# A change to a kernel

A Trainium2 kernel in raw Bass. Each change is traced through the code before it is run; then its result is given, and at the end why.

## The inputs

From the reference program:

~~~python
D_MODEL = 1024
BATCH = 1
SEQ = 2048
DEPTH = 1
DEC_BATCH = 1
DEC_SEQ = 32
PAST_LEN = 1024
CHUNK = 64
D_MIX = D_MODEL
ML_HEADS = 4
ML_DIM = 128
ML_WIDTH = ML_HEADS * ML_DIM
SB_HEADS = 8
SB_DIM = 64
SB_WIDTH = SB_HEADS * SB_DIM
Q_BLOCK = 128
D_FF = 2816
CONV_W = 3
EPS = 1e-6
SPLIT_SIZES = (ML_WIDTH, ML_WIDTH, ML_WIDTH, ML_WIDTH, ML_HEADS, ML_HEADS, SB_WIDTH, SB_WIDTH, SB_WIDTH)
D_IN = 4 * ML_WIDTH + 2 * ML_HEADS + 3 * SB_WIDTH
kernel_name = "hymba_mlstm_stickbreaking_convffn_step"
_drawn_inputs = setup_inputs
def setup_inputs(seed: int = 0) -> dict:
    key = jax.random.key(seed)
    ks = jax.random.split(key, 32)
    nrm = lambda k, shape: jax.random.normal(k, shape, jnp.float32)
    return {
        "x_prompt": nrm(ks[0], (BATCH, SEQ, D_MODEL)),
        "x_sample": nrm(ks[1], (DEC_BATCH, DEC_SEQ, D_MODEL)),
        "c_prompt": nrm(ks[2], (BATCH, D_MODEL)),
        "c_sample": nrm(ks[3], (DEC_BATCH, D_MODEL)),
        "state_mlstm_c": 0.1 * nrm(ks[4], (DEPTH, DEC_BATCH, ML_HEADS, ML_DIM, ML_DIM)),
        "state_mlstm_n": 0.5 * nrm(ks[5], (DEPTH, DEC_BATCH, ML_HEADS, ML_DIM)),
        "state_mlstm_m": 0.5 * nrm(ks[6], (DEPTH, DEC_BATCH, ML_HEADS)),
        "cache_sb_k": nrm(ks[7], (DEPTH, DEC_BATCH, PAST_LEN, SB_HEADS, SB_DIM)),
        "cache_sb_v": nrm(ks[8], (DEPTH, DEC_BATCH, PAST_LEN, SB_HEADS, SB_DIM)),
        "state_ffn_conv": nrm(ks[9], (DEPTH, DEC_BATCH, CONV_W - 1, 2 * D_FF)),
        "w_ada": 0.5 * D_MODEL ** -0.5 * nrm(ks[10], (DEPTH, D_MODEL, 6 * D_MODEL)),
        "b_ada": 0.01 * nrm(ks[11], (DEPTH, 6 * D_MODEL)),
        "norm1_w": 1.0 + 0.02 * nrm(ks[12], (DEPTH, D_MODEL)),
        "w_in": D_MODEL ** -0.5 * nrm(ks[13], (DEPTH, D_MODEL, D_IN)),
        "b_ig": 0.1 * nrm(ks[14], (DEPTH, ML_HEADS)),
        "b_fg": 3.0 + 0.5 * nrm(ks[15], (DEPTH, ML_HEADS)),
        "ml_norm_w": 1.0 + 0.02 * nrm(ks[16], (DEPTH, ML_HEADS, ML_DIM)),
        "sb_q_norm_w": 1.0 + 0.02 * nrm(ks[17], (DEPTH, SB_DIM)),
        "sb_k_norm_w": 1.0 + 0.02 * nrm(ks[18], (DEPTH, SB_DIM)),
        "sb_out_norm_w": 1.0 + 0.02 * nrm(ks[19], (DEPTH, SB_WIDTH)),
        "w_out": D_MIX ** -0.5 * nrm(ks[20], (DEPTH, D_MIX, D_MODEL)),
        "norm2_w": 1.0 + 0.02 * nrm(ks[21], (DEPTH, D_MODEL)),
        "w_up": D_MODEL ** -0.5 * nrm(ks[22], (DEPTH, D_MODEL, 2 * D_FF)),
        "w_conv": CONV_W ** -0.5 * nrm(ks[23], (DEPTH, CONV_W, 2 * D_FF)),
        "b_conv": 0.01 * nrm(ks[24], (DEPTH, 2 * D_FF)),
        "w_down": D_FF ** -0.5 * nrm(ks[25], (DEPTH, D_FF, D_MODEL)),
    }
def setup_inputs(seed=0):
    import zlib
    import numpy as np
    out = dict(_drawn_inputs(seed))
    spreads = {}
    factors = {'cache_sb_k': 4.362,
     'b_fg': 2.693,
     'ml_norm_w': 8.0,
     'sb_q_norm_w': 8.0,
     'sb_k_norm_w': 2.823,
     'sb_out_norm_w': 8.0,
     'norm2_w': 2.784,
     'b_conv': 8.0}
    for name, (base, spread) in spreads.items():
        noise = np.random.default_rng([zlib.crc32(name.encode()), seed]).standard_normal(out[name].shape)
        drawn = base * np.exp(spread * noise) if base else spread * noise
        out[name] = __import__('jax').numpy.asarray(drawn.astype(out[name].dtype))
    for name, factor in factors.items():
        out[name] = (out[name] * factor).astype(out[name].dtype)
    return out
~~~

## The kernel

This version passes the check below. Parts that the changes do not touch are left out, as marked.

~~~python
from contextlib import ExitStack
import numpy as np
import concourse.bass as bass
from concourse import mybir
F32 = mybir.dt.float32
F32R = mybir.dt.float32r
ACT = mybir.ActivationFunctionType
ALU = mybir.AluOpType
AX = mybir.AxisListType
P = 128
D = 1024
KD = D // P
SEQ, DEC, PAST = 2048, 32, 1024
NPT = SEQ // P
NT = NPT + 1
TOK = NT * P
MH, MD = 4, 128
SH, SD = 8, 64
W5 = 512
FF = 2816
NF = FF // P
# ... lines 22 to 32 left out
def at_least(eng, sem, value):
    if not (isinstance(value, int) and value <= 0):
        eng.wait_ge(sem, value)
def tok(t):
    return bass.ds(t * P, P)
class Kernel:
# ... lines 39 to 49 left out
    def sems(self, *names):
        return [self.sem(n) for n in names]
# ... lines 52 to 54 left out
def sbuf(nc, ctx, name, shape, dt=F32):
    return ctx.enter_context(nc.sbuf_tensor(name, shape, dt))
# ... lines 57 to 73 left out
def front(k, c, gc, dec):
# ... lines 75 to 80 left out
    NR, NW, NS, NB, NX = 2, 12, 3, 4, 3
# ... lines 82 to 84 left out
    last = NT - 1
    spans = [(n * W5, W5) for n in range(SEQ // W5)] + [(SEQ, P)]
    small_in, zero, sig_ready, silu_ready, mod_summed, rows_ready, mod_turned, mod_ready, lead, scale1 = k.sems(
# ... lines 88 to 91 left out
    squared, std1_ready, rstd1_ready, x_scaled, x_turned, act_part, dve_part, h_high, h_low = k.sems(
        "x_squared", "x_std", "x_rstd", "x_scaled", "x_turned", "h_act_part", "h_dve_part", "h_high", "h_low")
    raw_in = [k.sem(f"w_raw_loaded{n}") for n in range(NR)]
    w_high, w_low, w_used, summed, taken = k.sems("w_high", "w_low", "w_used", "projected", "psum_taken")
    stored = [k.sem(f"proj_stored{n}") for n in range(NS)]
    squares, reduced, std_ready, rstd_ready, scaled, weighted, q_scaled, turned, turn_taken = k.sems(
        "squares", "reduced", "std_ready", "rstd_ready", "scaled", "weighted", "q_weight_scaled", "qk_turned", "turn_taken")
    turn_low, low_stored = k.sems("turn_low", "low_stored")
    turn_stored = [k.sem("turn_stored0"), k.sem("turn_stored1")]
    wg_high, wg_low, gates_summed, gates_taken, pad_stored = k.sems(
        "wg_high", "wg_low", "gates_summed", "gates_taken", "pad_stored")
    gates_stored = [k.sem(f"gates_stored{n}") for n in range(3)]
    (rows_set, rows_in, biased, abs_ready, e_ready, l_ready, lf_ready, run_ready, ends_turned, ends_taken, joined, cut, ends_ready,
     before_ready, before_turned, before_taken, m_ready, u_ready, dl_ready, w_ready, diag_ready, w_turned, dec_summed, cols_taken,
     rows_stored, init_ready, m_kept, norms_in) = k.sems(
# ... lines 107 to 110 left out
    with ExitStack() as s:
# ... lines 112 to 117 left out
        ring = sbuf(nc, s, "pring", [P, KD, 2, W5], F32R)
# ... lines 119 to 155 left out
        end_a, end_b, end_m, before = (row[0:1, 0:HN].rearrange("o (h n) -> o h n", n=NT) for row in (FG, AB, LF, W1))
# ... lines 157 to 211 left out
        def _(act):
# ... lines 213 to 241 left out
            def take(n):
# ... lines 243 to 247 left out
                nc.scalar.activation(stage[:, n % NS], acc[:, n % NB],
                                     ACT.Sigmoid if ORDER[g] == 4 else ACT.Copy).then_inc(taken, 1)
# ... lines 250 to 318 left out
        def _(dve):
# ... lines 320 to 331 left out
            def gate_log():
# ... lines 333 to 335 left out
                v.tensor_scalar(IG, IG, gb[:, 0:1], None, ALU.add).then_inc(biased, 1)
                v.tensor_scalar(FG, FG, gb[:, 1:2], None, ALU.add).then_inc(biased, 1)
# ... lines 338 to 340 left out
                v.scalar_tensor_tensor(out=LF, in0=FG, scalar=0.0, in1=AB, op0=ALU.min, op1=ALU.subtract).then_inc(lf_ready, 1)
                dve.wait_ge(lf_ready, 1)
                v.tensor_tensor_scan(B, ones[:], LF, 0.0, ALU.mult, ALU.add).then_inc(run_ready, 1)
                v.tensor_tensor_scan(RUN, LF, IG, FAR, ALU.add, ALU.max).then_inc(run_ready, 1)
            def gate_ends():
# ... lines 346 to 350 left out
                v.tensor_tensor(before, end_b, init, ALU.add).then_inc(joined, 1)
                v.tensor_tensor(cut_b, cut_b, end_b, ALU.add).then_inc(cut, 1)
# ... lines 353 to 356 left out
                v.tensor_tensor_scan(flat(end_m), flat(cut_b), flat(end_a), 0.0, ALU.add, ALU.max).then_inc(ends_ready, 1)
# ... lines 358 to 362 left out
            def gate_rows():
# ... lines 364 to 366 left out
                v.scalar_tensor_tensor(out=M, in0=B, scalar=gcol[:, 0:1], in1=RUN, op0=ALU.add, op1=ALU.max).then_inc(m_ready, 1)
                v.tensor_tensor(G, IG, B, ALU.subtract).then_inc(u_ready, 1)
                dve.wait_ge(m_ready, 1)
                v.tensor_tensor(U, B, M, ALU.subtract).then_inc(u_ready, 1)
# ... lines 371 to 381 left out
            def turned_low(m):
                dve.wait_ge(turn_taken, m + 1)
                at_least(dve, low_stored, 16 * m)
                v.tensor_tensor(qL, pT, qH(m).bitcast(F32), ALU.subtract).then_inc(turn_low, 1)
            def norm(m):
# ... lines 387 to 392 left out
                v.tensor_reduce(nst[:, m % 2, 0], sq[:, m % 2].rearrange("p (h e) -> p h e", e=SD), AX.X,
                                ALU.add).then_inc(reduced, 1)
# ... lines 395 to 403 left out
            v.tensor_tensor(c["silu_c"][:], cT[:], sg[:], ALU.mult).then_inc(silu_ready, 1)
# ... lines 405 to 407 left out
            v.tensor_tensor(wgL[:], wg[:], wgH[:].bitcast(F32), ALU.subtract).then_inc(wg_low, 1)
            dve.wait_ge(small_in, 80)
            for n in range(4):
                dve.wait_ge(mod_summed, n + 1)
                at = slice(n * W5, (n + 1) * W5)
                v.tensor_tensor(rows[:, at], acc[0:2, n], bias[:, at], ALU.add).then_inc(rows_ready, 1)
            dve.wait_ge(mod_turned, 1)
            v.tensor_copy(c["mod"][:, 0:NMOD], acc[:, 0, 0:2 * NMOD].rearrange("p (j c) -> p j c", c=2)).then_inc(mod_ready, 1)
            dve.wait_ge(mod_ready, 1)
            v.tensor_scalar(c["A1"][:], c["mod"][:, KD:2 * KD, :], 1.0, None, ALU.add).then_inc(lead, 1)
# ... lines 418 to 446 left out
        def _(pool):
            g_ = nc.gpsimd
            def split_low(q):
                pool.wait_ge(w_high, q + 1)
                g_.tensor_tensor(weight(q, 1), raw[:, q % NR], weight(q, 0).bitcast(F32), ALU.subtract).then_inc(w_low, 1)
            def low(t):
                pool.wait_ge(h_high, t + 1)
                g_.tensor_tensor(hL[:, :, tok(t)], h_raw(t), hH[:, :, tok(t)].bitcast(F32), ALU.subtract).then_inc(h_low, 1)
# ... lines 455 to 531 left out
        def _(pe):
# ... lines 533 to 540 left out
            def modulate():
                pe.wait_ge(silu_ready, 1)
                for n in range(4):
# ... lines 544 to 547 left out
                    op.then_inc(mod_summed, 1)
# ... lines 549 to 551 left out
                op.then_inc(mod_turned, 1)
# ... lines 553 to 620 left out
def attention(k, c):
    nc, d = k.nc, k.d
    W4, NPB1 = 4, NPB + 1
    PROMPT, SAMPLE, KEYS, QUERIES = range(4)
# ... lines 625 to 629 left out
    heads[3] = [(SAMPLE, half, NPB, g) for half in range(2) for g in reversed(range(NPB // W4 + 1))] + heads[3]
# ... lines 631 to 639 left out
    before = lambda h: sum(items[n][0] == SAMPLE or items[n][1] < h for n in scored if items[n][0] != SAMPLE or h > 3)
    NZ, NX, RB, RS, RA, RC, RO = 3, 2, 4, 8, 4, 4, 8
# ... lines 642 to 644 left out
    (edge_set, nought_set, z_ready, pass_ready, stop_ready, left_ready, w_ready, turned, av_done, o_taken, past_k_in, past_v_in,
     sample_set, sample_stored) = k.sems(
# ... lines 647 to 650 left out
    with ExitStack() as s:
        Q = sbuf(nc, s, "aq", [P, 2, 2, SEQ], F32R)
        K = sbuf(nc, s, "ak", [P, 2, SEQ], F32R)
        V = sbuf(nc, s, "av", [P, 2, NPT, SD])
        B = sbuf(nc, s, "aB", [P, RB, W5])
        S = sbuf(nc, s, "aS", [P, RS, W5])
        C = sbuf(nc, s, "aC", [P, RC, SEQ + 1])
        A = sbuf(nc, s, "aA", [P, RA, W5])
        of = sbuf(nc, s, "aof", [P, RO, SD])
# ... lines 660 to 668 left out
        X = psum(nc, s, "a_x", [P, NX, W5])
        O = psum(nc, s, "a_out", [P, 2, W5])
# ... lines 671 to 688 left out
        def left(n):
            kind, a, i, g = items[n]
            at = SEQ - (i + 1) * P + W4 * g * P
            return C[:, row(n) % RC], at, at + width(n)
# ... lines 693 to 700 left out
        def _(sp):
            def load_part(h, at, sem):
                b = h % 2
                for dst, which, flip in ((K[:, b], 1, 0), (Q[:, b, 0], 0, 0), (Q[:, b, 1], 0, 1)):
                    for half in range(2):
                        sp.dma_start(dst[half * SD:(half + 1) * SD, at].bitcast(F32), d["qk_T"][which, half ^ flip, h, :, at]
                                     ).then_inc(sem, 16)
            def load(h):
                b = h % 2
                if h == 0:
                    load_part(h, slice(0, W5), first_in[0])
                else:
                    at_least(sp, z_ready, before(h - 1))
                    load_part(h, slice(0, SEQ), qk_in[b])
                    at_least(sp, av_done, before(h - 1))
                load_values(h)
                if h == 0:
                    for p in range(1, NPT // W4):
                        load_part(h, slice(p * W5, (p + 1) * W5), first_in[p])
# ... lines 720 to 755 left out
        def take(eng, copy, n):
# ... lines 757 to 760 left out
            elif kind == QUERIES:
                eng.wait_ge(sample_set, 3)
                for e in range(2):
                    rows = slice(e * SD, (e + 1) * SD)
# ... lines 765 to 773 left out
        def _(act):
# ... lines 775 to 782 left out
            def take_even(n):
                if n % 2 == 0:
                    take(act, lambda to, at: nc.scalar.activation(to, at, ACT.Copy), n)
# ... lines 786 to 790 left out
        def _(dve):
            v = nc.vector
            def passed(n, m):
# ... lines 794 to 798 left out
                v.tensor_tensor_scan(buf[:, a:b][:, ::-1], part(B, RB, n)[:, ::-1], nought[:, 0:width(n)],
                                     buf[:, b:b + 1], ALU.mult, ALU.add).then_inc(left_ready, 1)
# ... lines 801 to 822 left out
        def _(pool):
            nc.gpsimd.memset(C[:, :, SEQ:], 1.0).then_inc(edge_set, 1)
# ... lines 825 to 835 left out
        def _(pe):
            def z(n, m):
                kind, h, i, g = items[n]
                to = part(Z, NZ, n)
                span = slice(g * W5, g * W5 + width(n))
                if kind == PROMPT:
# ... lines 842 to 847 left out
                    for half in range(2):
                        mm = nc.tensor.matmul(to, Q[:, b, half, i * P:(i + 1) * P], K[:, b, span], start=(half == 0),
                                              stop=(half == 1), skip_group_check=True)
                else:
# ... lines 852 to 854 left out
                    for j in range(2):
                        mm = nc.tensor.matmul(to, qs[:, 2 * h + j], ks[:, 2 * h + j, span], start=(j == 0), stop=(j == 1),
                                              skip_group_check=True)
                if top(n):
                    far = c["far_r"][:] if kind == PROMPT else far_s[:].rearrange("p j t -> p (j t)")
                    mm = nc.tensor.matmul(to[:, width(n) - P:], far, c["ident_r"][:], start=False, stop=True,
                                          skip_group_check=True)
                mm.then_inc(z_ready, 1)
            def turn(n):
# ... lines 864 to 872 left out
                for j in range(parts):
                    mm = nc.tensor.transpose(X[:, n % NX, j * P:(j + 1) * P], src[:, j * P:(j + 1) * P], c["ident"][:])
                mm.then_inc(turned, 1)
            def av(n, m):
# ... lines 877 to 886 left out
                for j, b in enumerate(blocks(n)):
                    value = V[:, h % 2, b] if kind == PROMPT else vs[:, b, h * 4 * SD:(h + 1) * 4 * SD]
                    mm = nc.tensor.matmul(O[:, r % 2, 0:SD if kind == PROMPT else 4 * SD], weight[:, j * P:(j + 1) * P], value,
                                          start=(top(n) and j == 0), stop=(g == 0 and j == len(blocks(n)) - 1),
                                          skip_group_check=True)
                mm.then_inc(av_done, 1)
# ... lines 893 to 896 left out
def mlstm_output(k, c, gc, dec):
    nc, d = k.nc, k.d
    MA = MD + 1
# ... lines 900 to 902 left out
    (ones_ready, state_in, k_scaled, q_weighted, v_ready, vw_ready, turned, q_taken, k_taken, qw_taken, d_ready, s_ready,
     dm_ready, w_ready, sw_ready, num_ready, u_ready, decayed, c_ready, dn_ready, ab_ready, fl_ready, rd_ready, h_ready,
     c_stored) = k.sems(
        "ones_ready", "state_loaded", "k_scaled", "q_weighted", "v_ready", "v_weighted", "qk_turned", "q_taken", "k_taken",
        "qw_taken", "exponent_ready", "scores_ready", "exponent_masked", "weights_ready", "scores_weighted",
        "numerator_ready", "update_ready", "memory_decayed", "memory_ready", "den_ready", "den_abs", "den_floored",
        "den_inverse", "h_ready", "memory_stored")
# ... lines 910 to 917 stand in the diff
    x1_stored = [k.sem("x1_stored0"), k.sem("x1_stored1")]
    h2_stored = [k.sem("h2_stored0"), k.sem("h2_stored1")]
    (squared, root_ready, inverse_ready, x1_scaled, x1_turned, h2_act, h2_dve) = k.sems(
        "x1_squared", "x1_root", "x1_inverse", "x1_scaled", "x1_turned", "h2_act_part", "h2_dve_part")
    BY_ACT = 4
    (gate_in, rows_in, summed, std_ready, rstd_ready, normed, weighted, y_ready, y_turned,
     y_high, y_low, mix_ready, gated, x1_ready) = k.sems(
        "gate_loaded", "rows_loaded", "squares_summed", "std_ready", "rstd_ready",
        "normed", "weighted", "y_ready", "y_turned", "y_high", "y_low", "mix_ready", "gated", "x1_ready")
    with ExitStack() as s:
        with ExitStack() as over:
            wL_plain = sbuf(nc, over, "w_out_plain", [P, 2 * KD, W5])
# ... lines 930 to 938 left out
        with ExitStack() as over:
            yH = sbuf(nc, over, "eyH", [P, 2, KD, P], F32R)
            yL = sbuf(nc, over, "eyL", [P, 2, KD, P], F32R)
            gate = sbuf(nc, over, "egate", [P, 2, D])
            mix = sbuf(nc, over, "emix", [P, 2, D])
            res = sbuf(nc, over, "ex", [P, 2, D])
            xn = sbuf(nc, over, "exn", [P, 2, D])
            h2 = sbuf(nc, over, "eh2", [P, 2, KD, P])
# ... lines 947 to 953 stand in the diff
        RU = sbuf(nc, s, "mRU", [2, 2, MH, P])
        ks = sbuf(nc, s, "mks", [P, 2, MH, MD])
        qw = sbuf(nc, s, "mqw", [P, 2, MH, MD])
        VI = sbuf(nc, s, "mVI", [P, 2, MH, MA])
        VU = sbuf(nc, s, "mVU", [P, 2, MH, MA])
        T = sbuf(nc, s, "mT", [P, 2, 3, MH, P])
        DM = sbuf(nc, s, "mDM", [P, MH, P])
        WX = sbuf(nc, s, "mWX", [P, MH, P])
        SW = sbuf(nc, s, "mSW", [P, 2, MH, P])
# ... lines 963 to 968 stand in the diff
        pD = psum(nc, s, "mpD", [P, W5])
        pS = psum(nc, s, "mpS", [P, W5])
        block = s.enter_context(nc.Block())
        pairs = lambda ap: ap[:, :, 0:2 * MA].rearrange("p b (h e) -> p b h e", e=MA)
        heads = lambda ap: ap.rearrange("p (b h) e -> p b h e", b=2)
# ... lines 974 to 984 left out
        sample = lambda i: int(isinstance(i.t, int) and i.t == NPT)
        first = lambda i: isinstance(i.t, int) and i.t == 0
# ... lines 987 to 992 left out
        def _(sp):
# ... lines 994 to 1006 left out
            sp.dma_start(C[1][:], d["c_init"]).then_inc(state_in, 16)
            sp.dma_start(mod_rows[:], d["b_ada"][:, NMOD * P:].to_broadcast([2, NM * P])).then_inc(bias_in, 16)
            def body(t, u, r, first):
# ... lines 1010 to 1013 left out
                for n in range(3):
                    sp.dma_start(x[:, u, n].rearrange("p h e -> p (h e)"), d["proj_out"][n, tok(t), :]).then_inc(qkv_in[u], 16)
                sp.wait_ge(ones_ready, 2)
                sp.dma_start(LG[0:1, u], d["ug_d"][0:1, :, tok(t)]).then_inc(ug_in[u], 16)
# ... lines 1018 to 1024 stand in the diff
                                 d["w_out"].rearrange("(k p) n -> k p n", p=P)[bass.ds(r, 1), :, u * W5:(u + 1) * W5]
                                 .rearrange("o p n -> (o p) n")).then_inc(wo_in[u], 16)
            tiles(sp, body)
            sp.dma_start(wrow[:], d["y_norms"]).then_inc(rows_in, 16)
# ... lines 1029 to 1031 left out
            sp.wait_ge(mod_row, NPT)
            sp.dma_start(d["mods"], mod_rows[:]).then_inc(mod_stored, 16)
# ... lines 1034 to 1037 left out
            sp.wait_ge(mod_stored, 16)
            sp.wait_ge(mod_turned, 1)
# ... lines 1040 to 1043 left out
            for t in range(2):
                sp.dma_start(d["c_out"][t], C[t][:]).then_inc(c_stored, 16)
            for u in range(2):
                sp.wait_ge(stored[u], 16 * len(range(u, NT, 2)))
            sp.wait_ge(c_stored, 32)
            turns_of_four(sp, tile_slot)
        @block.gpsimd
        def _(pool):
            nc.gpsimd.memset(LG[:], 1.0).then_inc(ones_ready, 1)
# ... lines 1053 to 1059 stand in the diff
                    pool.wait_ge(wo_high, t + 1)
                    at = bass.ds(t, 1)
                    nc.gpsimd.tensor_tensor(halves(wL)[:, at], wL_plain[:, at], halves(wH)[:, at].bitcast(F32),
                                            ALU.subtract).then_inc(wo_low, 1)
            tiles(pool, body)
# ... lines 1065 to 1079 left out
        def _(act):
            def spread(i):
                act.wait_ge(y_in[i.j], 48 * i.q + 48)
                at_least(act, rstd_ready, i.t - 3)
                for h in range(MH + 1):
                    span = slice(h * MD, (h + 1) * MD) if h < MH else slice(W5, D)
                    op = nc.scalar.activation(sq[:, span], y[:, i.j, span], ACT.Square, accum_out=st[:, i.j, 0, h:h + 1])
# ... lines 1087 to 1091 left out
            def high(i):
                act.wait_ge(y_turned, i.t + 1)
                at_least(act, mix_ready, i.t - 1)
                nc.scalar.activation(yH[:, i.u], yT[:].rearrange("p (j e) -> p j e", e=P), ACT.Copy).then_inc(y_high, 1)
# ... lines 1096 to 1102 left out
            def scale_rows(i):
                act.wait_ge(inverse_ready, i.t + 1)
                at_least(act, x1_turned, i.t - 1)
                nc.scalar.activation(xn[:, i.u], mix[:, i.u], ACT.Copy, scale=xst[:, i.u, 2:3]).then_inc(x1_scaled, 1)
            def shift(i):
                act.wait_ge(x1_turned, i.t + 1)
                h2_free(act, i)
                for kk in range(BY_ACT):
                    by, add = modulated(i, kk)
                    op = nc.scalar.activation(h2[:, i.u, kk], xT[:, kk * P:(kk + 1) * P], ACT.Identity, bias=add, scale=by)
                op.then_inc(h2_act, 1)
            def tile_slot(i):
                if i.within(2):
                    high(i.ahead(2))
                squares(i)
                if i.within(3):
                    spread(i.ahead(3))
                scale_rows(i)
                if not first(i):
# ... lines 1122 to 1127 stand in the diff
                    act.wait_ge(turned, t - 1)
                    act.wait_ge(u_ready, t - 1)
                nc.scalar.activation(ks[:, u], x[:, u, 1], ACT.Copy, scale=MD ** -0.5).then_inc(k_scaled, 1)
                nc.scalar.activation(VI[:, u, :, 0:MD], x[:, u, 2], ACT.Copy).then_inc(v_ready, 1)
                act.wait_ge(turned, t + 1)
                nc.scalar.activation(T[:, u, 0], pT[:, 0].rearrange("p (h e) -> p h e", e=P), ACT.Copy).then_inc(q_taken, 1)
# ... lines 1134 to 1139 stand in the diff
                    nc.scalar.activation(halves(wH)[:, at], wL_plain[:, at], ACT.Copy).then_inc(wo_high, 1)
            tiles(act, body)
            for t in range(3):
                spread(Turn(t, t, 0))
            for t in range(2):
# ... lines 1145 to 1148 left out
        def _(dve):
# ... lines 1150 to 1163 left out
            def low(i):
                dve.wait_ge(y_high, i.t + 1)
                at_least(dve, mix_ready, i.t - 1)
                v.tensor_tensor(yL[:, i.u], yT[:].rearrange("p (j e) -> p j e", e=P), yH[:, i.u].bitcast(F32),
                                ALU.subtract).then_inc(y_low, 1)
            def gate_rows(i):
# ... lines 1170 to 1178 left out
                v.tensor_tensor(mix[:, i.u], mix[:, i.u], res[:, i.u], ALU.add).then_inc(x1_ready, 1)
# ... lines 1180 to 1191 left out
            def shift(i):
                dve.wait_ge(x1_turned, i.t + 1)
                h2_free(dve, i)
                for kk in range(BY_ACT, KD):
                    by, add = modulated(i, kk)
                    op = v.tensor_scalar(h2[:, i.u, kk], xT[:, kk * P:(kk + 1) * P], by, add, ALU.mult, ALU.add)
                op.then_inc(h2_dve, 1)
            def modulation():
                dve.wait_ge(mod_turned, 1)
                v.tensor_copy(c["mod"][:, 3 * KD:5 * KD], pm[:, 0:4 * KD].rearrange("p (j c) -> p j c", c=2)).then_inc(mod_ready, 1)
                dve.wait_ge(mod_ready, 1)
                v.tensor_scalar(c["A2"][:], c["mod"][:, 4 * KD:5 * KD, :], 1.0, None, ALU.add).then_inc(plus_one, 1)
                dve.wait_ge(plus_one, 1)
                v.tensor_tensor(c["A2"][:], c["A2"][:], c["norm2"][:].unsqueeze(2).to_broadcast([P, KD, 2]),
                                ALU.mult).then_inc(scale_ready, 1)
            gates = lambda t: gc[:, bass.ds(t, 1)].rearrange("p o q h -> p (o q) h")
            def prepare(chunk):
# ... lines 1209 to 1216 left out
                v.tensor_tensor(DM[:], pD[:].rearrange("p (h e) -> p h e", e=P),
                                c["farc"][:].unsqueeze(1).to_broadcast([P, MH, P]), ALU.add).then_inc(dm_ready, 1)
# ... lines 1219 to 1226 left out
            def memory(t):
                return C[1] if isinstance(t, int) and t == NPT else C[0]
            def decay(chunk):
# ... lines 1230 to 1232 left out
                if isinstance(t, int) and t == NPT:
# ... lines 1234 to 1236 left out
            def finish(chunk):
# ... lines 1238 to 1241 left out
                v.tensor_tensor(heads(state[:]), heads(state[:]), pairs(pT[:, 1:3]), ALU.add).then_inc(c_ready, 1)
# ... lines 1243 to 1249 left out
                dve.wait_ge(fl_ready, t + 1)
                v.reciprocal(dn[:, 3], dn[:, 2]).then_inc(rd_ready, 1)
                dve.wait_ge(rd_ready, t + 1)
                at_least(dve, stored[u], 16 * r)
                v.tensor_tensor(heads(H[:, u]), num[:, :, :, 0:MD],
# ... lines 1255 to 1263 stand in the diff
                    modulation_row(chunk[0] - 1)
                decay(chunk)
                weigh(nxt)
                finish(chunk)
# ... lines 1268 to 1271 left out
            dve.wait_ge(bias_in, 16)
# ... lines 1273 to 1281 left out
        def _(pe):
            t_ = nc.tensor
            def turn_y(i):
                pe.wait_ge(y_ready, 2 * i.t + 2)
                at_least(pe, y_low, i.t)
                for kk in range(KD):
                    mm = nc.tensor.transpose(yT[:, kk * P:(kk + 1) * P], y[:, i.j, kk * P:(kk + 1) * P],
                                             c["ident"][:])
                mm.then_inc(y_turned, 1)
            def tile_slot(i):
# ... lines 1292 to 1295 left out
                if isinstance(i.t, int) and i.t == 1:
                    pe.wait_ge(h_ready, NT)
                at_least(pe, gated, i.t - 1)
                for half in range(2):
                    cols = slice(half * W5, (half + 1) * W5)
                    for kk in range(KD):
                        for n, (a, w) in enumerate(((yH, wH), (yL, wH), (yH, wL))):
                            mm = nc.tensor.matmul(acc[:, i.u, cols], a[:, i.u, kk], w[:, kk, cols],
                                                  start=(kk == 0 and n == 0), stop=(kk == KD - 1 and n == 2))
                mm.then_inc(mix_ready, 1)
# ... lines 1306 to 1309 left out
            def turn_x1(i):
# ... lines 1311 to 1313 left out
                for kk in range(KD):
                    mm = nc.tensor.transpose(xT[:, kk * P:(kk + 1) * P], xn[:, i.u, kk * P:(kk + 1) * P], c["ident"][:])
                mm.then_inc(x1_turned, 1)
            def turn(chunk):
# ... lines 1318 to 1320 left out
                for h in range(MH):
                    mm = t_.matmul(pD[:, h * P:(h + 1) * P], LG[:, u, h], RU[:, u, h], start=(h == 0), stop=True,
                                   skip_group_check=True)
                mm.then_inc(d_ready, 1)
                pe.wait_ge(k_scaled, t + 1)
                pe.wait_ge(q_weighted, t + 1)
                at_least(pe, c_ready, t - 1)
                at_least(pe, q_taken, t)
                for n, src in enumerate((x[:, u, 0], qw[:, u], ks[:, u])):
                    for h in range(MH):
                        mm = t_.transpose(pT[:, n, h * P:(h + 1) * P], src[:, h], c["ident"][:])
# ... lines 1332 to 1343 stand in the diff
                pe.wait_ge(k_taken, t + 1)
                at_least(pe, sw_ready, t)
                for h in range(MH):
                    mm = t_.matmul(pS[:, h * P:(h + 1) * P], T[:, u, 2, h], T[:, u, 0, h], start=(h == 0), stop=True,
                                   skip_group_check=True)
                mm.then_inc(s_ready, 1)
            def numerator(chunk):
                t, u, r = chunk
                last = isinstance(t, int) and t == NPT
                state = C[1] if last else C[0]
# ... lines 1354 to 1357 left out
                elif isinstance(t, int) and t == 0:
                    pe.wait_ge(ones_ready, 4)
                at_least(pe, c_ready, t)
                for h in range(MH):
                    t_.matmul(pN[:, h // 2, (h % 2) * MA:(h % 2 + 1) * MA], T[:, u, 1, h], state[:, h],
                              start=(h % 2 == 0), stop=False, skip_group_check=True)
                pe.wait_ge(sw_ready, t + 1)
                for h in range(MH):
                    mm = t_.matmul(pN[:, h // 2, (h % 2) * MA:(h % 2 + 1) * MA], SW[:, u, h], VI[:, u, h],
                                   start=False, stop=True, skip_group_check=True)
                mm.then_inc(num_ready, 1)
            def update(chunk):
                t, u, r = chunk
                pe.wait_ge(vw_ready, t + 1)
                if not (isinstance(t, int) and t == NPT):
                    pe.wait_ge(qw_taken, t + 2)
                    pe.wait_ge(k_taken, t + 2)
                for h in range(MH):
                    mm = t_.matmul(pT[:, 1 + h // 2, (h % 2) * MA:(h % 2 + 1) * MA], ks[:, u, h], VU[:, u, h],
                                   start=(h % 2 == 0), stop=True, skip_group_check=True)
                mm.then_inc(u_ready, 1)
# ... lines 1379 to 1388 left out
            pe.wait_ge(mod_row, NPT)
            for j in range(2 * KD):
                at = (3 * KD - NMOD + j) * P
                mm = t_.transpose(pm[:, 2 * j:2 * j + 2], mod_rows[:, at:at + P], c["ident"][0:2, 0:2])
            mm.then_inc(mod_turned, 1)
# ... lines 1394 to 1396 left out
def ffn(k, c):
# ... lines 1398 to 1422 left out
    (h_high, h_low, w_high, w_low, up_done, up_taken, consts_in, zeroed, first_tap, second_tap, conv_done, silu_ready, act_ready,
     kept, turned, ends_taken, ends_stored, history_set, stored, early_stored) = k.sems(
# ... lines 1425 to 1428 left out
    first_act_in, gate_in, row_high, row_low, second_high, w_used, a_high, a_low, down_done, gated, y_ready = k.sems(
        "first_act_loaded", "gate_loaded", "w_down_high", "w_down_low", "second_w_high", "w_down_used", "act_high", "act_low",
        "down_done", "gated", "y_ready")
    with ExitStack() as s:
        with ExitStack() as over:
            freed = [sbuf(nc, over, f"dfreed{n}", [P, RANGE], F32R) for n in range(NV)]
        with ExitStack() as over:
            freed_plain = [sbuf(nc, over, f"dfreed_plain{n}", [P, RANGE]) for n in range(NV)]
        h = sbuf(nc, s, "fh", [P, NV, 2, KD, WT], F32R)
        with ExitStack() as over:
            rows18_plain = sbuf(nc, over, "drows18_plain", [P, 2, 2, W5])
        with ExitStack() as over:
            rows18 = sbuf(nc, over, "drows18", [P, 2, 2, W5], F32R)
            gate = sbuf(nc, over, "dgate", [P, 2, D])
            x = sbuf(nc, over, "dx", [P, 2, W5])
            y = sbuf(nc, over, "dy", [P, 2, W5])
# ... lines 1445 to 1447 left out
        with ExitStack() as over:
            third_plain = sbuf(nc, over, "dthird_plain", [P, TILE])
        with ExitStack() as over:
            third = sbuf(nc, over, "dthird", [P, TILE], F32R)
            ring5 = sbuf(nc, over, "dring", [P, 5, W5])
# ... lines 1453 to 1467 left out
        ring = [ring5[:, n] for n in range(5)] + [freed_plain[4][:, TILE + n * W5:TILE + (n + 1) * W5] for n in range(2)]
# ... lines 1469 to 1484 left out
        window = lambda w: slice(w * WT, (w + 1) * WT)
        def bank(q, w):
            return q % NV if isinstance(q, int) else w
# ... lines 1488 to 1494 left out
        def cols(n):
            return slice(n // NT * W5, (n // NT + 1) * W5)
# ... lines 1497 to 1580 left out
        def _(act):
            def split(i, j, after):
                act.wait_ge(raw_in[j], 16 * i + 16)
                at_least(act, up_done, after)
                nc.scalar.activation(wH[:, j], raw[:, j], ACT.Copy).then_inc(w_high, 1)
            def round_h(w):
                act.wait_ge(h_in[w], 16)
                nc.scalar.activation(hH[w], hL[w].bitcast(F32), ACT.Copy).then_inc(h_high, 1)
            def take_window(q, j, w):
                act.wait_ge(up_done, q + 1)
                at, end = w * WT, min((w + 1) * WT, SEQ)
                op = nc.scalar.activation(U[:, j, 2 + at:2 + end], acc[:, bank(q, w), 0:end - at], ACT.Copy)
                if end == SEQ:
                    op = nc.scalar.activation(U[:, j, S0:], acc[:, bank(q, w), SEQ - at:WT], ACT.Copy)
# ... lines 1595 to 1601 left out
            def silu(i, at=slice(0, SEQ + DEC)):
                nc.scalar.activation(V[:, 0, at], V[:, 0, at], ACT.Silu).then_inc(silu_ready, 1)
            def first_high(kks):
                for kk in kks:
# ... lines 1606 to 1608 left out
                    nc.scalar.activation(hi, row_plain(kk), ACT.Copy).then_inc(row_high, 1)
            def high(n, kks=slice(0, NF)):
# ... lines 1611 to 1615 left out
                nc.scalar.activation(at[:, 0, kks, 0:w], acts_plain[n % 3][:, 1, kks, 0:w], ACT.Copy).then_inc(a_high, 1)
# ... lines 1617 to 1636 left out
            for q, (w, j) in enumerate(last_pair()):
# ... lines 1638 to 1645 left out
                if (w, j) == (3, 0):
                    high(0, slice(0, LAST))
                if (w, j) == (3, 1):
                    first_high((21,))
                    act.wait_ge(conv_done, 2 * LAST + 1)
                    silu(LAST, slice(0, EARLY * P))
                if (w, j) == (4, 0):
                    first_high(range(12, 18))
            high(0, slice(LAST, NF))
# ... lines 1655 to 1658 left out
            for kk in range(NF):
# ... lines 1660 to 1664 left out
                nc.scalar.activation(row(kk)[0], ring[kk % NR], ACT.Copy).then_inc(second_high, 1)
# ... lines 1666 to 1668 left out
        def _(pool):
            def body(i, after):
                for j in range(2):
                    pool.wait_ge(w_high, 2 * i + j + 1)
                    at_least(pool, up_done, after[j])
                    nc.gpsimd.tensor_tensor(wL[:, j], raw[:, j], wH[:, j].bitcast(F32), ALU.subtract).then_inc(w_low, 1)
# ... lines 1675 to 1682 left out
            for m, kk in enumerate(ROWS):
                pool.wait_ge(row_high, m + 1)
                hi, lo = row(kk)
                nc.gpsimd.tensor_tensor(lo, row_plain(kk), hi.bitcast(F32), ALU.subtract).then_inc(row_low, 1)
            for n in range(SWITCH - 1):
                store(n)
            for kk in range(0, NF, 2):
                pool.wait_ge(second_high, kk + 1)
                hi, lo = row(kk)
                nc.gpsimd.tensor_tensor(lo, ring[kk % NR], hi.bitcast(F32), ALU.subtract).then_inc(second_low[0], 1)
# ... lines 1693 to 1697 left out
        def _(dve):
            v = nc.vector
            v.memset(U[:, :, 0:2], 0.0).then_inc(zeroed, 1)
            for w in range(NV):
                dve.wait_ge(h_high, w + 1)
                v.tensor_tensor(hL[w], hL[w].bitcast(F32), hH[w].bitcast(F32), ALU.subtract).then_inc(h_low, 1)
# ... lines 1704 to 1706 left out
            def taps(j, ft, ranges, base):
                tap = lambda m: cw[:, ft, m:m + 1].rearrange("p o m -> p (o m)")
                for at, u0, width in ranges:
                    v.tensor_scalar(V[:, j, at:at + width], U[:, j, u0:u0 + width], tap(0), cb[:, ft],
                                    ALU.mult, ALU.add).then_inc(first_tap, 1)
                for m, (at, u0, width) in enumerate(ranges):
                    dve.wait_ge(first_tap, base + m + 1)
                    v.scalar_tensor_tensor(out=V[:, j, at:at + width], in0=U[:, j, u0 + 1:u0 + 1 + width],
                                           scalar=tap(1), in1=V[:, j, at:at + width], op0=ALU.mult,
                                           op1=ALU.add).then_inc(second_tap, 1)
# ... lines 1717 to 1748 left out
            def low(n, kks=slice(0, NF)):
                at, w, t = act_of(n)
                dve.wait_ge(a_high, n + (kks.stop == NF) + 1)
                v.tensor_tensor(at[:, 1, kks, 0:w], acts_plain[n % 3][:, 1, kks, 0:w], at[:, 0, kks, 0:w].bitcast(F32),
                                ALU.subtract).then_inc(a_low, 1)
            def finish(n):
# ... lines 1755 to 1760 left out
                v.tensor_tensor(y[0:w, b], y[0:w, b], x[0:w, b], ALU.add).then_inc(y_ready, 1)
# ... lines 1762 to 1787 left out
            for n in range(ND):
# ... lines 1789 to 1795 left out
                if n == SWITCH - 2:
                    for kk in range(1, NF, 2):
                        dve.wait_ge(second_high, kk + 1)
                        hi, lo = row(kk)
                        v.tensor_tensor(lo, ring[kk % NR], hi.bitcast(F32), ALU.subtract).then_inc(second_low[1], 1)
# ... lines 1801 to 1803 left out
        def _(pe):
            def up(q, j, w):
                dst = acc[:, bank(q, w), 0:WT]
                for kk in range(KD):
                    for m, (a, b) in enumerate(((wH, hH), (wH, hL), (wL, hH))):
                        mm = nc.tensor.matmul(dst, a[:, j, kk], b[w][:, kk], start=(kk == 0 and m == 0),
                                              stop=(kk == KD - 1 and m == 2))
                mm.then_inc(up_done, 1)
# ... lines 1812 to 1819 left out
            def down(n):
# ... lines 1821 to 1823 left out
                for kk in range(NF):
# ... lines 1825 to 1831 left out
                    for m, (l, r) in enumerate(((0, hi), (1, hi), (0, lo))):
                        mm = nc.tensor.matmul(down_acc[0:w, n % 2], at[:, l, kk, 0:w], r, start=(kk == 0 and m == 0),
                                              stop=(kk == LAST and m == 2))
                    if n == SWITCH - 1 and kk < LAST:
                        mm.then_inc(w_used, 1)
                mm.then_inc(down_done, 1)
# ... lines 1838 to 1853 left out
            for m in range(2):
                mm = nc.tensor.transpose(acc[0:4 * NF, 0, m * P:(m + 1) * P],
                                         ends[:, m].rearrange("p r n -> p (r n)"), c["ident"][:])
            mm.then_inc(turned, 1)
# ... lines 1858 to 1894 left out
def layout(i):
# ... lines 1896 to 1899 left out
    w_in = np.asarray(i["w_in"])[0]
# ... lines 1901 to 1951 left out
~~~

## The check

Each version is built for the chip and then run in the instruction-level simulator with its race detector on. The run must end, and the outputs must be finite and agree with the reference within bounds. A version can fail by a data race, a semaphore race, a deadlock, NaN or inf, wrong values, a read of memory that it has not written, or a refusal by the build. The simulator fills memory that was never written with NaN and refuses most reads of bytes that still belong to an earlier tile. The race detector takes semaphore waits and drains, with what follows from them, as order. Queue order serves between TensorE's matmuls and transposes, except in the row-tile case below; on another engine it does not order a compute instruction's write after an earlier compute instruction's read, whatever the distance. It also counts as data races, when nothing orders them, two engines on one PSUM bank and 32-partition quadrant, reads included; two matmuls from different row tiles of one tiling mode into one bank and quadrant; and two Pool instructions in which different Q7 cores both read or both write the same 16 partitions, the cores being counted from each operand's start partition. A wait on an engine's compute instruction covers its earlier compute instructions. Most reads of SBUF or PSUM bytes last written under another tensor's name are refused, padding included.

## Change 1, to the kernel above

~~~diff
--- before.py
+++ after.py
@@ -910,8 +910,10 @@
     w_in = [k.sem("w_ada_loaded0"), k.sem("w_ada_loaded1")]
     wo_in = [k.sem("w_out_loaded0"), k.sem("w_out_loaded1")]
     wo_high, wo_low = k.sems("w_out_high", "w_out_low")
-    bias_in, mod_psum, mod_ready, mod_turned, mod_row, mod_stored, plus_one, scale_ready = k.sems(
-        "bias_loaded", "mod_summed", "mod_ready", "mod_turned", "mod_row_ready", "mod_stored", "scale_plus_one", "scale_ready")
+    bias_in, mod_ready, mod_turned, mod_row, mod_stored, plus_one, scale_ready = k.sems(
+        "bias_loaded", "mod_ready", "mod_turned", "mod_row_ready", "mod_stored", "scale_plus_one", "scale_ready")
+    wa_split, wa_done, c_set, low_rows = k.sems("w_ada_high", "w_ada_low", "c_parts_set", "mod_low_taken")
+    mod_half, mod_high = k.sems("mod_half_summed", "mod_high_added")
     NM = 6 * KD - NMOD
     y_in = [k.sem(f"tile_loaded{n}") for n in range(4)]
     res_in = [k.sem("residual_loaded0"), k.sem("residual_loaded1")]
@@ -947,7 +949,9 @@
             acc = psum(nc, over, "eacc", [P, 2, D])
             xT = psum(nc, over, "exT", [P, D])
             yT = psum(nc, over, "eyT", [P, D])
-        wa = sbuf(nc, s, "mwa", [P, 2, KD, 2 * P])
+        with ExitStack() as over:
+            wa = sbuf(nc, over, "mwa", [P, 2, KD, 2 * P])
+        wa_low = sbuf(nc, s, "mwaL", [P, 2, KD, 2 * P], F32R)
         mod_rows = sbuf(nc, s, "mmod_rows", [2, NM * P])
         x = sbuf(nc, s, "mx", [P, 2, 3, MH, MD])
         LG = sbuf(nc, s, "mLG", [2, 2, MH, P])
@@ -963,6 +967,9 @@
         C = [sbuf(nc, s, "mC0", [P, MH, MA]), sbuf(nc, s, "mC1", [P, MH, MA])]
         dn = sbuf(nc, s, "mdn", [P, 4, MH])
         H = sbuf(nc, s, "mH", [P, 2, MH, MD])
+        cHL = sbuf(nc, s, "mcHL", [P, KD, 34], F32R)
+        wa_high = sbuf(nc, s, "mwaH", [P, 2, KD // 2, 2 * P], F32R)
+        mod_low = sbuf(nc, s, "mmod_low", [2, 2 * P])
         pT = psum(nc, s, "mpT", [P, 3, W5])
         pN = psum(nc, s, "mpN", [P, 2, W5])
         pm = psum(nc, s, "mpm", [P, W5])
@@ -1018,7 +1025,7 @@
                 sp.dma_start(RU[1:2, u], d["ug_d"][1:2, :, tok(t)]).then_inc(ug_in[u], 16)
                 if not (isinstance(t, int) and t == NPT):
                     if not first:
-                        sp.wait_ge(mod_psum, t - 1)
+                        sp.wait_ge(mod_half, 2 * t - 2)
                     sp.dma_start(wa[:, u], d["w_ada"].rearrange("(k p) n -> p k n", p=P)
                                  [:, :, bass.ds(t * 2 * P + NMOD * P, 2 * P)]).then_inc(w_in[u], 16)
                     sp.dma_start(wL_plain[:, bass.ds(t, 1)].rearrange("p o n -> p (o n)"),
@@ -1053,7 +1060,17 @@
             nc.gpsimd.memset(RU[:], 1.0).then_inc(ones_ready, 1)
             nc.gpsimd.memset(VI[:], 1.0).then_inc(ones_ready, 1)
             nc.gpsimd.memset(C[0][:], 0.0).then_inc(ones_ready, 1)
+            pool.wait_ge(c_set, 2)
+            nc.gpsimd.tensor_tensor(cHL[:, :, 32:34], c["silu_c"][:], cHL[:, :, 0:2].bitcast(F32), ALU.subtract).then_inc(c_set, 1)
+            def split_low(t, u):
+                for e in range(2):
+                    half = slice(e * KD // 2, (e + 1) * KD // 2)
+                    pool.wait_ge(wa_split, 2 * t + e + 1)
+                    nc.gpsimd.tensor_tensor(wa_low[:, u, half], wa[:, u, half], wa_high[:, e].bitcast(F32), ALU.subtract
+                                            ).then_inc(wa_done, 1)
             def body(t, u, r, first):
+                if not (isinstance(t, int) and t == NPT):
+                    split_low(t, u)
                 pool.wait_ge(h_ready, t + 1)
                 pool.dma_start(d["h_d"][tok(t), :], H[:, u].rearrange("p h e -> p (h e)")).then_inc(stored[u], 16)
                 if not (isinstance(t, int) and t == NPT):
@@ -1122,6 +1139,15 @@
                     shift(i.ahead(-1))
             act.preload_act_table_set("natural_log_exp_and_others")
             act.wait_ge(ones_ready, 4)
+            nc.scalar.activation(cHL[:, :, 2:32], C[0][:].rearrange("p h m -> p (h m)")[:, 0:30 * KD]
+                                 .rearrange("p (k j) -> p k j", k=KD), ACT.Copy).then_inc(c_set, 1)
+            nc.scalar.activation(cHL[:, :, 0:2], c["silu_c"][:], ACT.Copy).then_inc(c_set, 1)
+            def split_high(t, u, r):
+                act.wait_ge(w_in[u], 16 * r + 16)
+                for e in range(2):
+                    at_least(act, mod_half, 2 * t + e - 1)
+                    at_least(act, wa_done, 2 * t + e - 1)
+                    nc.scalar.activation(wa_high[:, e], wa[:, u, e * KD // 2:(e + 1) * KD // 2], ACT.Copy).then_inc(wa_split, 1)
             def body(t, u, r, first):
                 act.wait_ge(qkv_in[u], 48 * r + 48)
                 if not first:
@@ -1134,6 +1160,14 @@
                 act.wait_ge(dm_ready, t + 1)
                 at_least(act, sw_ready, t)
                 nc.scalar.activation(WX[:], DM[:], ACT.Exp).then_inc(w_ready, 1)
+                if isinstance(t, int) and t == 0:
+                    split_high(0, 0, 0)
+                if not (isinstance(t, int) and t == 0):
+                    act.wait_ge(mod_half, 2 * t)
+                    at_least(act, mod_row, t - 1)
+                    nc.scalar.activation(mod_low[:], pm[32:34, 0:2 * P], ACT.Copy).then_inc(low_rows, 1)
+                    if not (isinstance(t, int) and t == NPT):
+                        split_high(t, u, r)
                 if not (isinstance(t, int) and t == NPT):
                     act.wait_ge(wo_in[u], 16 * r + 16)
                     at = bass.ds(t, 1)
@@ -1255,9 +1289,11 @@
                                 dn[:, 3].rearrange("p (b h) -> p b h", b=2).unsqueeze(3).to_broadcast([P, 2, 2, MD]),
                                 ALU.mult).then_inc(h_ready, 1)
             def modulation_row(t):
-                dve.wait_ge(mod_psum, t + 1)
+                dve.wait_ge(low_rows, t + 1)
                 span = bass.ds(t * 2 * P, 2 * P)
-                v.tensor_tensor(mod_rows[:, span], pm[0:2, 0:2 * P], mod_rows[:, span], ALU.add).then_inc(mod_row, 1)
+                v.tensor_tensor(mod_rows[:, span], pm[0:2, 0:2 * P], mod_rows[:, span], ALU.add).then_inc(mod_high, 1)
+                dve.wait_ge(mod_high, t + 1)
+                v.tensor_tensor(mod_rows[:, span], mod_rows[:, span], mod_low[:], ALU.add).then_inc(mod_row, 1)
             def slot(chunk, nxt):
                 prepare(nxt)
                 if not (isinstance(chunk[0], int) and chunk[0] == 0):
@@ -1332,12 +1368,17 @@
                 mm.then_inc(turned, 1)
             def modulate(chunk):
                 t, u, r = chunk
-                pe.wait_ge(w_in[u], 16 * r + 16)
                 at_least(pe, mod_row, t)
-                for kk in range(KD):
-                    mm = t_.matmul(pm[0:2, 0:2 * P], c["silu_c"][:, kk, :], wa[:, u, kk], start=(kk == 0),
-                                   stop=(kk == KD - 1))
-                mm.then_inc(mod_psum, 1)
+                if isinstance(t, int) and t == 0:
+                    pe.wait_ge(c_set, 3)
+                for e in range(2):
+                    pe.wait_ge(wa_done, 2 * t + e + 1)
+                    for kk in range(KD // 2):
+                        t_.matmul(pm[0:34, 0:2 * P], cHL[:, e * KD // 2 + kk, :], wa_high[:, e, kk], start=(e == 0 and kk == 0),
+                                  stop=False, skip_group_check=True)
+                        mm = t_.matmul(pm[0:2, 0:2 * P], cHL[:, e * KD // 2 + kk, 0:2], wa_low[:, u, e * KD // 2 + kk],
+                                       start=False, stop=(e == 1 and kk == KD // 2 - 1), skip_group_check=True)
+                    mm.then_inc(mod_half, 1)
             def scores(chunk):
                 t, u, r = chunk
                 pe.wait_ge(q_taken, t + 1)
~~~

### Trace

1. The hunks in order.
- Semaphores: `mod_psum` goes; `wa_split`, `wa_done`, `c_set`, `low_rows`, `mod_half`, `mod_high` come.
- SBUF: `wa` ("mwa", F32, [P,2,KD,256]) moves into its own `over` stack; `wa_low` ("mwaL", F32R, same shape) is allocated right after that stack closes.
- New tensors `cHL` [P,8,34] F32R, `wa_high` [P,2,4,256] F32R, `mod_low` [2,256].
- SP: the reload of `wa[:, u]` waits on `mod_half >= 2t-2`.
- Pool: writes `cHL[:, :, 32:34]`; `split_low` writes `wa_low` from `wa` and `wa_high`.
- ACT: fills `cHL[:, :, 0:32]`; `split_high` writes `wa_high[:, e]` from `wa`.
- ACT body: copies `pm[32:34, 0:256]` into `mod_low`, then calls `split_high`.
- DVE `modulation_row`: two adds, waits on `low_rows` and `mod_high`.
- PE `modulate`: matmuls into `pm[0:34]` and `pm[0:2]`, `mod_half` incremented twice per tile.

2. Addresses of `wa` and `wa_low`. `with ExitStack() as over: wa = sbuf(...)` releases the 2·8·256·4 = 16384 bytes per partition on exit, and `wa_low` of the same size is the next allocation. The kernel uses this idiom for overlays (`freed` and `freed_plain`, `rows18_plain` and `rows18`), so the two names cover the same bytes element for element, and `split_low` works in place.

3. Does any read meet bytes last written under the other name? Tile t=0, u=0:
- SP's DMA writes `wa[:, 0]` under "mwa".
- ACT reads `wa[:, 0, 0:4]` and `wa[:, 0, 4:8]` after `w_in[0] >= 16`: last writer "mwa".
- Pool, e=0, after `wa_split >= 1`, reads `wa[:, 0, 0:4]` and writes `wa_low[:, 0, 0:4]`. ACT's e=1 read covers kk 4..7, bytes Pool rewrites only after `wa_split >= 2`.
- PE reads `wa_low[:, 0, kk]` after `wa_done >= e+1`: last writer "mwaL".
At t=2 the DMA rewrites all of slot 0 under "mwa" before ACT reads it again. Every read uses the name of the last write.

4. Reload of a slot. At t=2 SP waits `mod_half >= 2`, both halves of tile 0. PE reached those after `wa_done >= 2`, which followed `wa_split >= 2`, so the ACT, Pool and PE accesses to slot 0 precede the DMA. At t=15: `mod_half >= 28`, tiles 0..13, and slot 1 was last used by tile 13. The old wait `mod_psum >= t-1` is 0 at t=1 if `first` is false there, and `2t-2` is likewise 0. The slot is protected.

5. Reuse of `wa_high[:, e]`. For t=1, e=0 ACT waits `mod_half >= 1` and `wa_done >= 1`: the PE and Pool reads of half 0 in tile 0. For e=1 both values are 2. For t=15, e=1 they are 30, the second increments of tile 14. Writes follow their earlier readers. PE's read of `wa_high[:, e]` is ordered through `wa_done >= 2t+e+1`, which Pool raises after `wa_split >= 2t+e+1`.

6. `cHL`. ACT reads `C[0]` flat columns 0:240 of 516 after `ones_ready >= 4`, zeros from the memset, and writes columns 2:32, then 0:2. `c_set >= 2` can only be met by those two, since Pool's increment follows its own wait. PE waits `c_set >= 3` at t=0, so all 34 columns are written. `silu_c[:, kk, :]` fed `pm[0:2]` before, so it is [P,8,2], matching both uses.

7. Is ACT's new read of `C[0]` ordered before DVE's first write of it in `decay(0)`? The waits of `decay` are left out. The printed DVE order in `slot` is `prepare(nxt)`, `modulation_row`, `decay(chunk)`. `prepare` reads `pD` into `DM`; `prepare(1)` overwrites `DM`, which ACT's Exp of tile 0 reads before incrementing `w_ready`. Ordering that write needs a wait on an ACT instruction later than the `cHL` copies, and such a wait covers ACT's earlier instructions. The wait itself is in omitted lines, so the printed code shows no fault here and does not fully close it.

8. PSUM bits in `pm`. The first matmul has `start=True` on partitions 0:34, quadrants 0 and 1. The Trainium skill, "PSUM — Partial Sum Buffer", states that such a matmul clears the written bits of the bank over the quadrants it writes. All later ones have `start=False` and accumulate. Rows 0:2 receive cH·wH + cH·wL, rows 32:34 receive cL·wH, rows 2:32 zeros. DVE adds both to the bias. Only cL·wL is dropped, the same three-term split used for `yH, yL, wH, wL`. All matmuls contract over 128 partitions from partition 0, so no differing row tiles arise.

9. Engines on `pm`'s bank, tile 0's result.
- ACT in body t=1 waits `mod_half >= 2`, reads `pm[32:34]`, increments `low_rows` to 1.
- DVE `modulation_row(0)` waits `low_rows >= 1`, reads `pm[0:2]`; that wait also carries PE's completion.
- PE `modulate(1)` waits `mod_row >= 1`, raised by DVE's second add, which follows `mod_high >= 1` and `low_rows >= 1`.
The three engines take the bank in turn. The closing transposes wait `mod_row >= 16`, after ACT's last read in body t=16 (`mod_half >= 32`, `low_rows` reaching 16).

10. `mod_low`. ACT's body t writes it after `mod_row >= t-1`: at t=2 that is DVE's second add of row 0, its reader. DVE's read-after-write on `mod_rows` is held by `dve.wait_ge(mod_high, t + 1)`. Both SBUF inputs of the second add start at partition 0. The ACT copy moves partitions 32:34 to 0:2, both quadrant starts; the Trainium skill does not say whether ScalarE's input and output starts must agree.

11. Can the new waits form a cycle?
- ACT body t waits `mod_half >= 2t`, PE's `modulate(t-1)`.
- That needs `wa_done >= 2t`, Pool's `split_low(t-1)`, which comes after Pool's `h_ready >= t-1` and `wo_high >= t-1` and needs `wa_split >= 2t` from ACT body t-1.
- DVE `slot(t, t+1)` runs `prepare(t+1)`, then waits `low_rows >= t` from ACT body t. ACT reaches that copy after `dm_ready >= t+1` and `sw_ready >= t`, from `prepare(t)` and earlier slots.
- `h_ready >= t-1` comes from `finish(t-2)`, two slots back.
- `modulate(t-1)` needs `mod_row >= t-1`, row t-2, done in `slot(t-1)`.
The place of `modulate` in PE's loop is left out. DVE previously waited in `slot(t)` for `modulate(t-1)`, so that call precedes anything on PE needing `decay(t)` or `finish(t)`. What remains is whether ACT body t-1 needs PE work placed after `modulate(t-1)`: it needs `turned >= t` and `d_ready` of tile t-1, and ACT body t needs `modulate(t-1)` only after its own copies and Exp. A cycle requires `modulate(t-1)` to come before `turn(t-1)`, which the printed lines do not show.

12. Operands and space. Pool touches SBUF only, all operands starting at partition 0. F32R outputs from ACT and Pool have 4-byte elements. Both matmul operands are F32R; the outputs have 34 and 2 partitions, 256 columns, within one bank. SBUF grows by 1088 + 8192 + 1024 = 10304 bytes; the total cannot be formed.

13. Weighing. No printed line yields a fault. The riskiest new access is the DMA into `wa[:, u]` over bytes PE reads as `wa_low`, closed by `sp.wait_ge(mod_half, 2 * t - 2)`. Residual risks, in order: a build refusal over the F32R matmul shapes or space, a deadlock from PE's unseen order, the `C[0]` read of step 7. The version is expected to pass.

Verdict before the run: it passes the check (chance of passing: 66 in 100).

### Result

The version passed the check.

## Why change 1 passed

A near version failed with a data race:

~~~text
RaceCondition: Single-core race (core 0)
WRITE(ex) without proper synchronization with prior op READ(mmod_rows) that updates mod_stored_159 to 16, but this WRITE only waited on mod_stored_159 >= 0 since its last clear or decrement (34 increments before that are not counted). Both are SDMA packets (numbered per (queue, engine) ring, over the whole run, in the order their producers registered them): prior is packets on HWDGE queue of SP (qSPDynamicHW) engines 0,1 (#542 on engine 0); current is packets on HWDGE queue of SP (qSPDynamicHW) engines 0,1,2,3,4,5,6,7,8,9,10,11,12,13,14,15 (#543 on engine 0): the two DMAs spray these bytes ove [cut]
[cut]
~~~

From that version to this one:

~~~diff
--- before.py
+++ after.py
@@ -953,7 +953,4 @@
             wa = sbuf(nc, over, "mwa", [P, 2, KD, 2 * P])
         wa_low = sbuf(nc, s, "mwaL", [P, 2, KD, 2 * P], F32R)
-        cHL = sbuf(nc, s, "mcHL", [P, KD, 34], F32R)
-        wa_high = sbuf(nc, s, "mwaH", [P, 2, KD // 2, 2 * P], F32R)
-        mod_low = sbuf(nc, s, "mmod_low", [2, 2 * P])
         mod_rows = sbuf(nc, s, "mmod_rows", [2, NM * P])
         x = sbuf(nc, s, "mx", [P, 2, 3, MH, MD])
@@ -971,4 +968,7 @@
         dn = sbuf(nc, s, "mdn", [P, 4, MH])
         H = sbuf(nc, s, "mH", [P, 2, MH, MD])
+        cHL = sbuf(nc, s, "mcHL", [P, KD, 34], F32R)
+        wa_high = sbuf(nc, s, "mwaH", [P, 2, KD // 2, 2 * P], F32R)
+        mod_low = sbuf(nc, s, "mmod_low", [2, 2 * P])
         pT = psum(nc, s, "mpT", [P, 3, W5])
         pN = psum(nc, s, "mpN", [P, 2, W5])
~~~

The fragile point is SBUF layout. The `over` stack holding `yH, yL, gate, mix, res, xn, h2` is released, so the mLSTM tensors reuse its bytes.

Counting per partition from the start of that stack, with sequential unpadded allocation (inferred, and consistent with the message), each tensor takes 8192 bytes, so `res` ("ex") lies at 32768–40960. `wa` and `wa_low` share 0–16384. `mod_rows` has 16·256 floats, 16384 bytes, so it fills 16384–32768 and ends where `res` begins.

The near version allocated `cHL`, `wa_high` and `mod_low` (1088 + 8192 + 1024 = 10304 bytes) before `mod_rows`. That moved it to 26688–43072, across `res`. The message names that pair: the load of "ex" against the read by `sp.dma_start(d["mods"], mod_rows[:]).then_inc(mod_stored, 16)`, with only `mod_stored >= 0` waited. That load therefore precedes `sp.wait_ge(mod_stored, 16)`, likely in the omitted lines between the two.

The rule comes from the message and the Trainium skill, "DMA: Bandwidth & Descriptors": sharing a queue does not order two DMAs that spray the shared bytes over different engines, and the page's cure is to wait on the first DMA's completion semaphore before issuing the second.

The passing version allocates the three tensors after `H`, so every older tensor keeps its address. `mod_rows` lies under `gate` and `mix`, whose first writes likely follow that wait. `res` still lies over `x`. Behaviour on the chip: not run.

The trace in hindsight. The forecast was right. One step claims too much. Step 11 says a cycle requires `modulate(t-1)` to come before `turn(t-1)`, but placing it after `turn(t+1)` would close one too. That call waits `k_scaled >= t+2` from ACT body t+1, which follows body t's `act.wait_ge(mod_half, 2 * t)`, and the printed lines do not exclude that order. Steps 3 to 6, 9 and 10 closed the new semaphore and PSUM risks, and their counts hold.

The trace missed the risk that broke the near version. Step 2 saw that `wa` and `wa_low` share bytes, but never laid the new tensors against the released `yH…h2` stack. Step 12 gave their 10304 bytes only as growth, and step 13 ranked the `wa[:, u]` reload as riskiest.

Steps 7 and 11 rested on left-out lines, and step 2 inferred the allocator's behaviour from an idiom. The result settles four doubts for the build and simulator only: space, the F32R matmul shapes, PE's order and the `C[0]` read. The partition-shifting copy of step 10 also ran.

To carry over. When a tensor is added in a scope whose bytes are shared with a released `ExitStack`, compute the byte ranges of every tensor allocated after it. For each pair that newly overlaps, find the wait or drain that orders the later phase's first write, on each engine and queue, after the earlier phase's last reads and writes.
